# A change to a kernel

A Trainium2 kernel in raw Bass. Each change is traced through the code before it is run; then its result is given, and at the end why.

## The inputs

From the reference program:

~~~python
D_MODEL = 1024
BATCH = 1
SEQ = 512
DEPTH = 2
CTX_LEN = 256
GRID_W = 64
N_MOD = 6
RMS_EPS = 1e-6
NEG_INF = -1e30
D_POOL = D_MODEL // 2
POOL_WINDOWS = (2, 4, 8, 16)
D_POOL_GROUP = D_POOL // len(POOL_WINDOWS)
NA_HEAD_DIM = 64
D_NA = D_MODEL - D_POOL
NA_HEADS = D_NA // NA_HEAD_DIM
WIN_R = 8
WIN_C = 16
D_IN_EVEN = D_POOL + 3 * D_NA
RW_HEAD = 64
RW_HEADS = D_MODEL // RW_HEAD
DECAY_LORA = 64
AAA_LORA = 64
GATE_LORA = 128
GN_EPS = 64e-5
D_FF = 4 * D_MODEL
MEM_LEN = 256
HEAD_DIM = 64
N_CONV_GROUPS = 6
CONV_CH = N_CONV_GROUPS * HEAD_DIM
CONV_WIDTH = 31
N_Q_HEADS = 6
N_KV_HEADS = 2
SWA_Q = N_Q_HEADS * HEAD_DIM
SWA_KV = N_KV_HEADS * HEAD_DIM
WINDOW = 128
BLOCK = 128
N_MEM_HEADS = 4
MEM_W = N_MEM_HEADS * HEAD_DIM
D_MIX = CONV_CH + SWA_Q + MEM_W
D_IN = 2 * CONV_CH + SWA_Q + 2 * SWA_KV + MEM_W
D_FF_2 = 2816
ROPE_THETA = 10000.0
EPS = 1e-6
_drawn_inputs = setup_inputs
def setup_inputs(seed=0):
    out = dict(first_inputs(seed))
    for name, value in second_inputs(seed + 1).items():
        if name != "x":
            out[name + "_2"] = value
    return out
def setup_inputs(seed=0):
    import zlib
    import numpy as np
    out = dict(_drawn_inputs(seed))
    spreads = {}
    factors = {'ev_rpb': 8.0,
     'rw_w1': 8.0,
     'rw_w2': 8.0,
     'rw_a0': 3.79,
     'rw_a1': 4.809,
     'rw_a2': 4.802,
     'rw_kk': 3.08,
     'rw_lnb': 8.0,
     'ffn1_norm_2': 4.893,
     'mix_norm_2': 4.823,
     'conv_b_2': 2.883,
     'conv_ln_g_2': 4.988,
     'conv_ln_b_2': 5.543,
     'swa_q_norm_2': 8.0,
     'swa_k_norm_2': 8.0,
     'swa_sinks_2': 50.472,
     'mem_norm_2': 8.0,
     'mem_q_norm_2': 8.0,
     'mem_k_norm_2': 8.0,
     'ffn2_norm_2': 5.398}
    for name, (base, spread) in spreads.items():
        noise = np.random.default_rng([zlib.crc32(name.encode()), seed]).standard_normal(out[name].shape)
        drawn = base * np.exp(spread * noise) if base else spread * noise
        out[name] = jnp.asarray(drawn.astype(out[name].dtype))
    for name, factor in factors.items():
        out[name] = (out[name] * factor).astype(out[name].dtype)
    return out
~~~

## The kernel

This version passes the check below. Parts that the changes do not touch are left out, as marked.

~~~python
from collections import defaultdict, namedtuple
from contextlib import ExitStack
import numpy as np
import concourse.bass as bass
from concourse import mybir
P = 128
D = 1024
KD = D // P
LAT = 512
CTX = 256
TOK = LAT + CTX
FF1 = 4096
# ... lines 13 to 15 left out
C = 64
CHUNKS = TOK // C
# ... lines 18 to 21 left out
PANEL = KD * COLS
# ... lines 23 to 43 left out
def mlp_order(beside):
    for step, (kind, g) in enumerate(mlp_steps(len(FF1_GROUPS))):
# ... lines 46 to 59 left out
def units(order, sizes, wide=False):
    return [(at, item, c) for at, item in enumerate(order) for c in cuts(item, sizes, wide)]
# ... lines 62 to 176 left out
def pack_constants():
# ... lines 178 to 185 left out
    half = C // 2
    first = p[None, :] % C < half
    put("rotate", np.where(same & first & (p[:, None] == p[None, :] + half), -1.0, 0.0)
        + np.where(same & ~first & (p[:, None] == p[None, :] - half), 1.0, 0.0))
# ... lines 190 to 204 left out
    put("inv_freq", (10000.0 ** (-(2 * (p % half)).astype(np.float32) / C)).astype(np.float32)[:, None])
# ... lines 206 to 220 left out
def build_program(nc, panels, vecs, consts, x_in, c_in, mem_in, pool_w, bias, pos, window_in, out, x_save):
    npanels = panels.shape[0]
    with ExitStack() as ctx:
# ... lines 224 to 242 left out
        ps = ctx.enter_context(nc.psum_tensor("ps", [P, 8, 512], F32))
        def area(at, *shape):
            n = int(np.prod(shape))
            flat = arena[:, at:at + n]
# ... lines 247 to 249 left out
            return flat.rearrange(f"p ({names}) -> p {names}", **{"abcd"[i]: s for i, s in enumerate(shape)})
# ... lines 251 to 282 left out
        SUMS = 3
# ... lines 284 to 308 left out
        def half_rows(half, cut):
            return slice(cut.rows * half, cut.rows * (half + 1))
# ... lines 311 to 315 left out
        def right_parts(src, name, cut):
            at = RING0 + SUMS * PANEL
            n = KD // 2 * cut.side
            if cut.sub is None:
                return [area(at + (name - 1) * n, KD // 2, cut.side)[:, 0:cut.rows]]
            if name == 1:
                return [right_block(src, 0, 1, cut)]
            if name < 4:
                return [area(at + (name - 2) * n, KD // 2, cut.side)]
            return [area(at + 2 * n, 2, cut.side), rstd.rearrange("p (k m) -> p k m", m=cut.side)]
# ... lines 326 to 330 left out
        def product_right(src, name, cut):
            raw = {1: (0, 0), 2: (1, 0), 3: (1, 1)}
            if name in raw:
                parts = [right_block(src, *raw[name], cut)]
            else:
                parts = right_parts(src, {4: 4, 5: 1, 6: 2, 7: 3}[name], cut)
            return [part[:, k, :] for part in parts for k in range(part.shape[1])]
# ... lines 338 to 368 left out
        def even_pairs():
            pairs = []
            for ch in range(PAIRS // 2):
                for qt in range(TOK // P):
                    lat = qt < LAT // P
                    lo = 0 if lat else LAT
                    at = (7 - 2 * qt) * 64
                    pairs.append(dict(
                        q=qT[:, ch, qt * P:(qt + 1) * P], raw=kT[:, ch, LAT:TOK], biased=kT[:, ch, 0:LAT] if lat else None,
                        bias=[bias_sb[ch % 2][:, h, at:at + LAT] for h in range(2)] if lat else None, table=ch, sinks=None,
# ... lines 379 to 382 left out
        def conformer_pairs(l):
            pairs = []
            for ch in range(3):
                for qb in range(LAT // P):
                    lo = max(0, qb - 1)
                    n = (qb + 1 - lo) * P
                    pairs.append(dict(
                        q=q2[:, ch, qb * P:(qb + 1) * P], raw=None, biased=q2[:, 3, lo * P:(qb + 1) * P],
# ... lines 391 to 393 left out
            for ch in range(2):
                for qb in range(LAT // P):
                    pairs.append(dict(
                        q=q2[:, 4 + ch, qb * P:(qb + 1) * P], raw=mk2[:, ch, :], biased=None, bias=None, table=None, sinks=None,
# ... lines 398 to 400 left out
        def widths(pair):
            return [key.shape[1] if key is not None else 0 for key in (pair["biased"], pair["raw"])]
        def score_banks(pairs, scored):
            plan, last, side = [], {}, 0
            for pair in pairs:
                both = pair["raw"] is not None and pair["biased"] is not None
                use = {}
                for part in ("raw", "biased"):
                    if pair[part] is not None:
                        bank = (2 if part == "raw" else 0) if both else side
                        use[part] = (bank, last.get(bank, 0))
                        scored += 2
                        last[bank] = scored
                side = 0 if both else 2 - side
                plan.append(use)
            return plan
        def soft_at(i, h, what):
            o = 8 * (i % 2) + 4 * h + what
            return soft[:, o:o + 1]
        NEGMAX, SUM, SINK, RAWMAX = range(4)
        def turned_block(h, t):
            if h == 0:
                return ps[:, 4 + t // 4, (t % 4) * P:(t % 4 + 1) * P]
            return ps[:, 6, t * P:(t + 1) * P] if t < 4 else ps[:, 5, (t - 2) * P:(t - 1) * P]
        def turned_ps(h, w):
            lo = 4 * 512 if h == 0 else 6 * 512 - max(0, w - 512)
            return ps.rearrange("p a b -> p (a b)")[:, lo:lo + w]
        def turned_sb(i, h, w):
            return (turned_a[i % 2] if h == 0 else turned_b)[:, 0:w]
        def turned_tile(i, h, w, t):
            if h == 0:
                o = t * P
            else:
                o = (t - 4) * P if t >= 4 else max(0, w - 512) + t * P
            return (turned_a[i % 2] if h == 0 else turned_b)[:, o:o + P]
        SCORED_OF_CHUNK = 2 * (LAT // P) * 2 + 2 * (CTX // P)
        CONV_TILES, HEAD_TILES = 6, 6
        MIX_STEPS = CONV_TILES + HEAD_TILES + LAT // P
        POOL_CHANNEL = 2
        HEAD_ITEMS = {6: [0], 7: [1, 2], 8: [3], 9: [4], 10: [5], 11: [6], 12: [7]}
        ITEMS = 8
        ROPED = range(2, 6)
        def item(it):
            return mk2[:, it, :] if it < 2 else q2[:, it - 2, :]
        def item_width(it):
            return CTX if it < 2 else LAT
        def item_stat(it):
            return w_sb.rearrange("p a b -> p (a b)")[:, 8 * it:8 * it + 2 * (item_width(it) // P)]
        def stat_bank(it):
            return 4 + 3 * (it % 2)
        spread = reset[:, 0:LAT]
        def item_spread(it):
            return mem_r if it == 1 else spread[:, 0:item_width(it)]
        def spread_free(it):
            return {0: 0, 1: 0, 2: 1}.get(it, it)
        DVE_TAPS = {2: 4, 3: 6, 4: 6, 5: 7, 6: 7, 7: 3, 8: 3, 9: 3, 10: 3, 11: 3, 12: 3}
        POOL_TAPS = {6: 4, 7: 5, 8: 5, 9: 5, 10: 5, 11: 5, 12: 2}
        PAIR_TAPS = 2
        LN_MEAN, LN_CENTRE, LN_SQUARES, LN_VAR = 9, 10, 12, 13
        def tap_order():
            order = [(0, tap) for tap in range(10)]
            left = [[(0, tap) for tap in range(10, TAPS)], [(1, tap) for tap in range(TAPS)]]
            while left[0]:
                order += [left[0].pop(0), left[1].pop(0)]
            return order + left[1]
        TAP_ORDER = tap_order()
        def conv_sigmoid(c):
            return sig[:, c, :] if c < 2 else spread
        XX, MIX, MIX2 = Y, area(W0, KD, TOK), X
        K = area(W0 + UNIT, KD, TOK)
        V = area(X0, CHUNKS // 2, D)
        R = area(H0, KD, LAT)
        decay_in, a_in = area(H0 + KD * LAT, TOK), area(H0 + KD * LAT + TOK, TOK)
        gate_in = area(H0 + KD * LAT + 2 * TOK, LAT)
        LORA_SLOT = 3
        lora2 = area(RING0 + LORA_SLOT * PANEL, 3, D)
        k_sum = area(RING0 + LORA_SLOT * PANEL + 3 * D, LAT)
        y_pair = area(RING0 + LORA_SLOT * PANEL + 3 * D + LAT, LAT)
        GROUPS, SIZE = 3, 4
        state = sb("state", [P, 2, 2, C])
        omka = sb("omka", [P, KD])
        w_sb = sb("w", [P, 2, C])
        token_stat = w_sb[:, 1, 0:TOK // P]
        chunk_decay = sb("chunk_decay", [P, 2, CHUNKS, 2])
        RUN = CTX
        reset_mask, v_turned = reset[:, 0:RUN], reset[:, RUN:RUN + LAT]
        state_sum = sb("state_sum", [P, 2, C])
        soft = state_sum[:, 0, 0:16]
        BLOCK = CHUNKS * C
        LAT_CHUNKS = LAT // C
        KR = 2 * LAT + CTX
        bk = [area(Y0 + d * 2 * BLOCK, CHUNKS // 2, 4, C) for d in range(2)]
        kr_at = [[Y0 + 4 * BLOCK + (2 * par + d) * KR for d in range(2)] for par in range(2)]
        kr_lat = [[area(o, LAT_CHUNKS, 2, C) for o in pair] for pair in kr_at]
        kr_ctx = [[area(o + 2 * LAT, CTX_CHUNKS, C) for o in pair] for pair in kr_at]
        F0 = Y0 + 4 * BLOCK + 4 * KR
        f_kk = area(F0, CHUNKS, C)
        f_b = [area(F0 + (1 + d) * TOK, CHUNKS, C) for d in range(2)]
        f_k = [area(F0 + (3 + d) * TOK, CHUNKS, C) for d in range(2)]
        f_inv = [area(RING0 + d * TOK, CHUNKS, C) for d in range(2)]
        f_inc = area(RING0 + 2 * TOK, CHUNKS, C)
        SETS0 = RING0 + 3 * TOK
        SET = 2 * SIZE * (2 * P + 2 * C)
        bkn, uv, xt, bv = [], [], [], []
        for par in range(2):
            o = SETS0 + par * SET
            bkn.append([area(o + d * SIZE * P, SIZE, P) for d in range(2)])
            uv.append([area(o + (2 + d) * SIZE * P, SIZE // 2, 2, P) for d in range(2)])
            xt.append([area(o + 4 * SIZE * P + d * SIZE * C, SIZE // 2, 2, C) for d in range(2)])
            bv.append(area(o + 4 * SIZE * P + 2 * SIZE * C, 2, 2, SIZE // 2, C))
        CG0 = SETS0 + 2 * SET
        couple = [area(CG0 + d * 6 * SIZE * C, 3, 2, SIZE, C) for d in range(2)]
        X1 = CG0 + 12 * SIZE * C
        x_sb = [area(o, SIZE // 2, 2, C) for o in (F0 + 5 * TOK, X1)]
        lx_sb = [area(X1 + (1 + d) * SIZE * C, 2, SIZE // 2, C) for d in range(2)]
        out_panel = [area(W0 + UNIT, KD, COLS), area(F0, KD - 1, COLS)]
        out_last = area(RING0, COLS)
        assert (KD - 1) * COLS <= 5 * TOK and COLS <= 3 * TOK
        assert F0 + 5 * TOK + SIZE * C == Y0 + 2 * UNIT and X1 + 3 * SIZE * C == RING0 + 3 * PANEL
        chunked = lambda f: f.rearrange("p (c t) -> p c t", t=C)
        E_HALF = float(np.exp(-0.5))
        def half(h):
            return slice(C * h, C * h + C)
        def first_chunk(d, g):
            return ((LAT_CHUNKS, 0, SIZE), (LAT_CHUNKS, SIZE, 0))[d][g]
        def places(d, g):
            for q in range(SIZE // 2):
                for e in range(2):
                    yield q, e, 1 - e, first_chunk(d, g) + 2 * q + e
        def place(d, g, s):
            l = s if d == 0 else SIZE - 1 - s
            return l // 2, l % 2, 1 - l % 2, first_chunk(d, g) + l
        def kk_part(par, d, c, h):
            return kr_lat[par][d][half(h), c, 0, :] if c < LAT_CHUNKS else kr_ctx[par][d][half(h), c - LAT_CHUNKS, :]
        def blocks(d):
            first, second = slice(C // 2 * d, C // 2 * d + C // 2), slice(C // 2 * (1 - d), C // 2 * (1 - d) + C // 2)
            return first, second
        def shifted(at, part):
            return slice(at + part.start, at + part.stop)
        def level_mask(d, level):
            m = ccol("level_t" if d == 0 else "level", C * level, C).bitcast(I32)
            return m.unsqueeze(1).broadcast_to([P, SIZE, C])
        def both_banks(d):
            return ps[:, 2 * d:2 * d + 2, :]
        def flat(x):
            return x.rearrange("p a b -> p (a b)")
        def flat2(x):
            return x.rearrange("p a b c -> p (a b) c")
        def to_states(group):
            p, g = divmod(group, GROUPS)
            return (CHUNKS - 1) * p + SIZE * (g + 1) - (g == GROUPS - 1)
# ... lines 552 to 694 left out
        def _(sp):
# ... lines 696 to 722 left out
            def even_in():
                for j, tiles in enumerate((8, 8, 8, TOK // P)):
# ... lines 725 to 787 left out
        def _(pool):
# ... lines 789 to 826 left out
            def tables():
                pool.wait_ge(sem("x_chunk"), 4 * KD)
                pool.dma_start(pos_i.bitcast(I32), pos).then_inc(sem("pos"), 16)
                pool.dma_start(window, window_in).then_inc(sem("pos"), 16)
# ... lines 831 to 838 left out
        def _(pe):
# ... lines 840 to 916 left out
            def post(src, i, which):
# ... lines 918 to 921 left out
                for t in range(hi // P):
                    for j, c in enumerate((0, KD - 1)):
# ... lines 924 to 942 left out
            def attention(pairs, l):
# ... lines 944 to 961 left out
                for i in range(len(pairs) + 2):
                    if i < len(pairs):
                        pair = pairs[i]
                        for part in ("biased", "raw"):
                            if pair[part] is not None:
# ... lines 967 to 969 left out
                                for h in range(2):
                                    ins = pe.matmul(ps[:, bank + h, 0:pair[part].shape[1]], pair["q"][half(h)],
                                                    pair[part][half(h)], start=True, stop=True)
# ... lines 973 to 982 left out
                    if i >= 2:
# ... lines 984 to 989 left out
                        for t in range(w // P):
                            for h in range(2):
                                ins = pe.matmul(ps[half(h), 7, 0:P], pairs[j]["values"][h][t], turned_tile(j, h, w, t),
# ... lines 993 to 1002 left out
            def fill(count):
                for _ in range(count):
                    at = len(filled)
                    if at == 4 * (KD - 1):
                        return
                    m, k = divmod(at, KD - 1)
                    if at == 0:
# ... lines 1010 to 1016 left out
                    filled.append(at)
# ... lines 1018 to 1053 left out
            def mlp(segs, beside):
                ends = {}
                between = None
                for item in mlp_order(beside):
# ... lines 1058 to 1068 left out
                    for at, c in enumerate(fast):
                        if at == 0 and (part == 0 or item == ("up", 0, 1)):
# ... lines 1071 to 1148 left out
            def odd_in():
# ... lines 1150 to 1154 left out
                banks += [(2, a, b, ps[:, WIDE + j, :]) for j, (a, b) in enumerate(SEG2)]
# ... lines 1156 to 1181 left out
                for m, stop in enumerate((("norm", 0, 0), ("lora", 1, 0), ("lora", 1, 1), None)):
# ... lines 1183 to 1194 left out
            def prep(t, d, k):
                p, g = divmod(t, GROUPS)
                par, lat = t % 2, g > 0
                if k == 0:
# ... lines 1199 to 1202 left out
                    for q, e, pos, c in places(d, g):
                        o = (2 * q + pos) * C
                        for h in range(2):
                            ins = pe.matmul(ps[half(h), bank, o:o + C], bk[d][half(h), c // 2, 2 * e + pos, :],
# ... lines 1207 to 1210 left out
                    for q, e, pos, c in places(d, g):
                        o = (2 * q + pos) * 2 * C
                        for h in range(2):
                            right = flat(kr_lat[p % 2][d][half(h), c, :, :]) if lat else kk_part(p % 2, d, c, h)
                            ins = pe.matmul(ps[:, 2 * d + h, o:o + (2 * C if lat else C)],
                                            flat(bk[d][half(h), c // 2, 2 * e:2 * e + 2, :]), right, start=True, stop=True)
                    ins.then_inc(sem(f"big{d}"), one(f"big{d}"))
                elif k == 1:
# ... lines 1219 to 1221 left out
                    pe.wait_ge(sem(f"couple{d}"), t + 1)
                    pe.wait_ge(sem(f"v_ready{d}"), t + 1)
                    for q, e, pos, c in places(d, g):
                        rows = half(1 - pos)
                        for h in range(2):
                            ins = pe.matmul(ps[half(h), 2 * d + pos, q * C:(q + 1) * C], couple[d][rows, 0, h, 2 * q + pos, :],
                                            uv[par][d][rows, q, e, half(h)], start=True, stop=True)
                    ins.then_inc(sem(f"values{d}"), one(f"values{d}"))
                else:
                    level, part = divmod(k - 2, 3)
                    if part == 0:
# ... lines 1233 to 1236 left out
                        if level == 0:
                            bank = misc("turned", t, d)
                            for q, e, pos, c in places(d, g):
# ... lines 1240 to 1246 left out
                        pe.wait_ge(sem(f"z_ready{d}"), LEVELS * t + level + 2)
                        turn_inverse(t, d, ps[:, 2 * d + 1, 2 * P:4 * P])
            def turn_inverse(t, d, dest):
                for q in range(SIZE // 2):
                    ins = pe.transpose(dest[:, q * P:(q + 1) * P], flat(xt[t % 2][d][:, q, :, :]), ident)
                ins.then_inc(sem(f"x_turned{d}"), one(f"x_turned{d}"))
            def left_product(t, d, level):
                first, second = blocks(d)
                for q in range(SIZE // 2):
                    for pos in range(2):
                        for h in range(2):
                            left, right = couple[d][:, 0, h, 2 * q + pos, :], x_sb[d][:, q, h, :]
                            if level < LEVEL_STEPS - 1:
                                ins = pe.matmul(ps[half(h), 2 * d + pos, q * C:(q + 1) * C], left[half(pos), :], right[half(pos), :],
                                                start=True, stop=True)
                            else:
                                rows = shifted(C * pos, first)
                                ins = pe.matmul(ps[shifted(C * h, second), 2 * d + pos, q * C // 2:(q + 1) * C // 2],
                                                left[rows, second], right[rows, first], start=True, stop=True)
                ins.then_inc(sem(f"lx{d}"), one(f"lx{d}"))
            def right_product(t, d, level):
                first, second = blocks(d)
                for q in range(SIZE // 2):
                    for pos in range(2):
                        i = 2 * q + pos
                        for h in range(2):
                            left, right = lx_sb[d][:, pos, q, :], xt[t % 2][d][:, q, pos, :]
                            if level < LEVEL_STEPS - 1:
                                ins = pe.matmul(ps[half(h), 2 * d, 2 * P + i * C:2 * P + (i + 1) * C], left[half(h), :],
                                                right[half(h), :], start=True, stop=True)
                            else:
                                rows = shifted(C * h, second)
                                ins = pe.matmul(ps[shifted(C * h, first), 2 * d, 2 * P + i * C // 2:2 * P + (i + 1) * C // 2],
                                                left[rows, 0:C // 2], right[rows, second], start=True, stop=True)
                ins.then_inc(sem(f"z{d}"), one(f"z{d}"))
            def scan(t, s, part):
                p, g = divmod(t, GROUPS)
                par, step = t % 2, CHUNKS * p + SIZE * g + s
                buf = step % 2
                if part == 0:
                    pe.wait_ge(sem("state"), step + 1)
                    for d in range(2):
                        q, e, pos, c = place(d, g, s)
                        for h in range(2):
                            ins = pe.matmul(ps[half(h), 6, d * C:(d + 1) * C], kk_part(p % 2, d, c, h), state[half(h), buf, d, :],
                                            start=True, stop=True)
                    ins.then_inc(sem("from_state"), one("from_state"))
                elif part == 1:
                    pe.wait_ge(sem("residual"), step + 1)
                    for d in range(2):
                        if s == 0:
                            pe.wait_ge(sem(f"z_ready{d}"), LEVELS * (t + 1))
                        q, e, pos, c = place(d, g, s)
                        for h in range(2):
                            ins = pe.matmul(ps[half(pos), 6 + h, (4 + d) * C:(5 + d) * C], xt[par][d][half(h), q, pos, :],
                                            w_sb[half(h), d, :], start=True, stop=True)
                    ins.then_inc(sem("solved"), one("solved"))
                else:
                    pe.wait_ge(sem("update"), step + 1)
                    if s == 0:
                        for d in range(2):
                            pe.wait_ge(sem(f"bkn_ready{d}"), t + 1)
                    if s < SIZE - 1 or g < GROUPS - 1:
                        for d in range(2):
                            q, e, pos, c = place(d, g, s)
                            for h in range(2):
                                ins = pe.matmul(ps[half(h), 6, (2 + d) * C:(3 + d) * C], bkn[par][d][:, 2 * q + e, half(h)],
                                                uv[par][d][:, q, e, half(h)], start=True, stop=True)
                        ins.then_inc(sem("to_state"), one("to_state"))
# ... lines 1316 to 1325 stand in the diff
                    a, b = SEG2[d]
                    for side in range(2):
                        bank = misc("lora", p, side, i, d)
                        pe.matmul(ps[:, bank, 0:b - a], lora2[half(side), i, p * P:(p + 1) * P],
                                  (decay_in, a_in)[i][half(side), a:b], start=True, stop=True).then_inc(
                                      sem("lora_pe"), one("lora_pe"))
                elif what == "norm":
                    for j, (a, b) in enumerate(SEG2):
                        pe.wait_ge(sem("key_square"), 2 * p + j + 1)
                        bank = misc("norm", p, j)
                        pe.matmul(ps[:, bank, 0:b - a], head_ones, square[:, 0, a:b], start=True, stop=True).then_inc(
                            sem("key_norm"), one("key_norm"))
            def readout(p, what):
                if what == "centre":
                    pe.wait_ge(sem("y_read"), LAT_CHUNKS * (p + 1))
                    pe.matmul(ps[:, misc(what, p), :], head_ones, y_pair, start=True, stop=True).then_inc(
                        sem("ro_mean"), one("ro_mean"))
                elif what == "turn":
                    bank = misc(what, p)
                    for t in range(LAT // P):
                        ins = pe.transpose(ps[:, bank, t * P:(t + 1) * P], V[:, t, p * P:(p + 1) * P], ident)
                    ins.then_inc(sem("ro_v"), one("ro_v"))
                elif what == "bonus":
                    pe.wait_ge(sem("bonus_in"), p + 1)
                    pe.matmul(ps[:, misc(what, p), :], head_ones, R[:, p, :], start=True, stop=True).then_inc(
                        sem("ro_rk"), one("ro_rk"))
                elif what == "var":
                    pe.wait_ge(sem("ro_square"), p + 1)
                    pe.matmul(ps[:, misc(what, p), :], head_ones, square[:, 0, 0:LAT], start=True, stop=True).then_inc(
                        sem("ro_sum"), one("ro_sum"))
                elif what == "gate":
                    pe.matmul(ps[:, misc(what, p), :], lora2[:, 2, p * P:(p + 1) * P], gate_in, start=True, stop=True).then_inc(
                        sem("ro_gate"), one("ro_gate"))
            def mix_in(l):
                w = panel()
                columns(w, [0], H, SEGM, ready="h_dve")
                root(1)
                columns(w, [1], H, SEGM)
                for t in range(2):
                    accumulate(tile()[:, 0:CTX], lambda k: H[:, k, LAT + t * P:LAT + (t + 1) * P],
                               lambda k: w[:, k, CTX:2 * CTX])
                base = ITEMS * l
                for s in range(MIX_STEPS):
                    if s % 4 == 0:
                        w = panel()
                    if s < CONV_TILES + HEAD_TILES:
                        columns(w, [s % 4], H, SEG1, ready="h_dve" if s == 0 else None)
                    else:
                        rows(w, 0, P, H, [s % 4], 0)
                    for it in HEAD_ITEMS.get(s, ()):
                        pe.wait_ge(sem("head_square"), base + it + 1)
                        if base + it - 1 > 0:
                            pe.wait_ge(sem("head_var"), base + it - 1)
                        for t in range(item_width(it) // P):
                            ins = pe.matmul(ps[:, stat_bank(it), 2 * t:2 * t + 2], square[:, it % 2, t * P:(t + 1) * P],
                                            head_ones[:, 0:P:C], start=True, stop=True)
                        ins.then_inc(sem("head_sum"), one("head_sum"))
                    for it in HEAD_ITEMS.get(s - 1, ()):
                        pe.wait_ge(sem("head_spread"), base + it + 1)
                        if base + it > 0:
                            pe.wait_ge(sem("normed"), base + it)
                        for t in range(item_width(it) // P):
                            ins = pe.transpose(ps[:, 5, t * P:(t + 1) * P], item_spread(it)[:, t * P:(t + 1) * P], ident)
                        ins.then_inc(sem("head_turned"), one("head_turned"))
                    for it in HEAD_ITEMS.get(s - 2, ()):
                        if it in ROPED:
                            pe.wait_ge(sem("normed"), base + it + 1)
                            if n["rotated"] > 0:
                                pe.wait_ge(sem("rotated_read"), n["rotated"])
# ... lines 1395 to 1400 left out
        def _(act):
# ... lines 1402 to 1426 left out
            def norm_mod(i, which):
# ... lines 1428 to 1440 left out
                for c in range(KD):
                    act.wait_ge(sem("scaled"), more("scaled"))
                    for v, (a, b) in enumerate(((0, LAT), (LAT, TOK))):
# ... lines 1444 to 1496 left out
            def post(src, i, which):
                hi = TOK if i == 0 else LAT
                act.wait_ge(sem("gains"), 2 if i == 0 else 4)
                def scale_chunk(c):
                    act.wait_ge(sem("square"), n["sq"])
                    for v, (a, b) in enumerate(((0, LAT), (LAT, TOK))):
# ... lines 1503 to 1648 left out
            def prep(t, d, k):
                p, g = divmod(t, GROUPS)
                par = t % 2
                if k == 0:
# ... lines 1653 to 1656 left out
                    act.copy(flat2(xt[par][d]), unit).then_inc(sem(f"unit{d}"), one(f"unit{d}"))
                    tile0 = first_chunk(d, g) // 2
                    for e in range(2):
                        ins = act.copy(uv[par][d][half(e), :, e, :], V[half(e), tile0:tile0 + SIZE // 2, p * P:(p + 1) * P])
                    ins.then_inc(sem(f"v_ready{d}"), one(f"v_ready{d}"))
                elif k == 1:
# ... lines 1663 to 1665 left out
                    act.copy(bv[par][:, d, :, :, :].rearrange("p a b c -> p a (b c)"), both_banks(d)[:, :, 0:P]).then_inc(
                        sem(f"bv_ready{d}"), one(f"bv_ready{d}"))
                else:
# ... lines 1669 to 1680 left out
                    elif part == 1:
                        if level == 0:
                            bank, _ = MISC[("turned", t, d)]
                            act.wait_ge(sem(f"turned{d}"), t + 1)
                            act.copy(flat(bkn[par][d]), ps[:, bank, :]).then_inc(sem(f"bkn_ready{d}"), one(f"bkn_ready{d}"))
# ... lines 1686 to 1690 left out
            def scan(t, s, part):
                p, g = divmod(t, GROUPS)
                if part == 1:
                    act.wait_ge(sem("solved"), CHUNKS * p + SIZE * g + s + 1)
                    for d in range(2):
                        q, e, pos, c = place(d, g, s)
                        ins = act.copy(uv[t % 2][d][half(pos), q, e, :].rearrange("p (h v) -> p h v", h=2),
                                       ps[half(pos), 6:8, (4 + d) * C:(5 + d) * C])
                    ins.then_inc(sem("update"), one("update"))
# ... lines 1700 to 1730 left out
            def readout(p, what):
# ... lines 1732 to 1737 left out
                elif what == "squares":
                    act.wait_ge(sem("ro_centred"), p + 1)
                    act.activation(square[:, 0, 0:LAT], y_pair, ACT.Square).then_inc(sem("ro_square"), one("ro_square"))
# ... lines 1741 to 1788 left out
        def _(dve):
            n, more, one = counting()
            def settle(ins):
                ins.then_inc(sem("own"), one("own"))
                dve.wait_ge(sem("own"), n["own"])
# ... lines 1794 to 1863 left out
            def even_in():
                u, s0, s1 = pool_buf
                GAP = 8
                parts = ((0, LAT, GAP), (LAT, TOK, GAP + LAT + GAP))
                dve.wait_ge(sem("const_in"), 16)
                settle(dve.memset(u, 0.0))
                for g, w in enumerate(POOL_WINDOWS):
                    for a, b, o in parts:
# ... lines 1872 to 1881 left out
                    for a, b, o in parts:
                        ins = dve.tensor_scalar(diff[:, a:b], src[:, o - w // 2:o - w // 2 + b - a], 1.0 / w, None, ALU.mult)
                    settle(ins)
                    for a, b, o in parts:
# ... lines 1886 to 1888 left out
                    for a, b, o in parts:
# ... lines 1890 to 1911 left out
                    dve.wait_ge(sem("own"), n["last_tap", c])
                    ins = dve.scalar_tensor_tensor(conv_y[:, c, :], src, w, conv_y[:, c, :], ALU.mult, ALU.add)
                ins.then_inc(sem("own"), one("own"))
# ... lines 1915 to 1921 left out
                dve.wait_ge(sem("own"), max(n["last_tap", 0], n["last_tap", 1]))
# ... lines 1923 to 1934 left out
            def attention(pairs, l):
                base = n["unit"]
                def score(i):
# ... lines 1938 to 1941 left out
                    for part in banks[i]:
                        bank, _ = banks[i][part]
                        for h in range(2):
                            if i >= 2 and part == ("raw" if wr else "biased"):
                                dve.wait_ge(sem(f"flipped{h}"), base + i - 1)
                            S = probs[:, 2 * (i % 2) + h, :]
                            if part == "raw":
# ... lines 1949 to 2011 left out
                    dve.tensor_tensor(src[:, c, 0:hi], src[:, c, 0:hi], r, ALU.mult).then_inc(sem("own"), one("own"))
# ... lines 2013 to 2016 left out
                dve.wait_ge(sem("own"), count)
# ... lines 2018 to 2024 left out
            def mlp(segs, beside):
# ... lines 2026 to 2030 left out
                for at, item in enumerate(order):
# ... lines 2032 to 2036 left out
                    w = ring[SLOT[base + at]]
# ... lines 2038 to 2129 left out
            def next_unit(todo, base, total, source, item):
                if not todo:
                    return None
                at, following, c = todo[0]
                fresh = following[0:2] != item[0:2] or item == ("up", 0, 0)
                return dict(panel=base + at, left=total, cut=c, right=source(following) if fresh else None,
                            kept=c.sub is not None and following[0] == "up" and item != ("up", 0, 0))
            def right_sum(after, name, x, y, op, count=1):
                src, c = after["right"], after["cut"]
                lo = 0
                parts = right_parts(src, name, c)
                for i, part in enumerate(parts):
# ... lines 2142 to 2284 left out
            def swiglu(l, which):
# ... lines 2286 to 2295 left out
                for at, item in enumerate(order):
# ... lines 2297 to 2301 left out
                    w = ring[SLOT[base + at]]
# ... lines 2303 to 2306 left out
                    elif kind == "up":
                        seven(w, ffn_left, fast[0], after, corner, gated(g, part))
                        late.append((g, part))
                        if order[at + 1][0] == "down":
# ... lines 2311 to 2341 left out
            def odd_in():
# ... lines 2343 to 2360 left out
                def raw(dest, segs):
# ... lines 2362 to 2364 left out
                for j, (a, b) in enumerate(SEG2):
# ... lines 2366 to 2371 left out
                raw(square[:, 0, :], SEG2)
                mix(5, MIX2, LAT)
                raw(square[:, 1, :], SEG2)
                mix(3, MIX, TOK)
                raw(rstd[:, :], SEG1)
# ... lines 2377 to 2382 left out
                dve.wait_ge(sem("mix"), n["mix"])
                copies(R, range(4), SEG1)
                dve.wait_ge(sem("tile_free"), n["tile_free"])
                settle(dve.memset(reset_mask, 1.0))
                settle(dve.memset(chunked(reset_mask)[:, :, 0:1], 0.0))
                dve.wait_ge(sem("lora"), 3)
                dve.tensor_copy(stat[:, 15:16], reset[:, 0:1]).then_inc(sem("entered"), one("entered"))
                left = {("lora", 1, 1): [4], ("recip", 0, RECIPS - 1): [5], ("run", 0, 2): [6], ("k_sum", 0, 0): [7]}
                for step in EARLY:
                    feature(0, *step)
                    copies(R, left.get(step, []), SEG1)
                dve.wait_ge(sem("tile_free"), n["tile_free"])
            def each_chunk(m, count):
                return m.unsqueeze(1).broadcast_to([m.shape[0], count, m.shape[1]])
            def prep(t, d, k):
                p, g = divmod(t, GROUPS)
                par = t % 2
                z = flat2(xt[par][d])
                if k == 0:
                    bank, _ = MISC[("small", t, d)]
                    dve.wait_ge(sem(f"unit{d}"), t + 1)
                    dve.wait_ge(sem(f"small{d}"), t + 1)
                    dve.copy_predicated(z, level_mask(d, 0), chunked(ps[:, bank, 0:2 * P])).then_inc(
                        sem(f"z_ready{d}"), one(f"z_ready{d}"))
                    dve.wait_ge(sem(f"big{d}"), t + 1)
                    mask = ccol("gram_mask", 2 * C * d, 2 * C)
                    for h in range(2):
                        raw = ps[:, 2 * d + h, :].rearrange("p (c k t) -> p c k t", k=2, t=C)
                        if g > 0:
                            dest = couple[d][:, 0:2 + par:1 + par, h, :, :].rearrange("p k c t -> p c k t")
                            m = mask.rearrange("p (k t) -> p k t", k=2).unsqueeze(1).broadcast_to([P, SIZE, 2, C])
                            ins = dve.tensor_tensor(dest, raw, m, ALU.mult)
                        else:
                            ins = dve.tensor_tensor(couple[d][:, 0, h, :, :], raw[:, :, 0, :], each_chunk(mask[:, 0:C], SIZE), ALU.mult)
                    ins.then_inc(sem(f"couple{d}"), one(f"couple{d}"))
                elif k > 2 and (k - 2) % 3 == 1:
                    level = (k - 2) // 3
                    dve.wait_ge(sem(f"z{d}"), LEVEL_STEPS * t + level + 1)
                    if level < LEVEL_STEPS - 1:
                        ins = dve.copy_predicated(z, level_mask(d, level + 1), chunked(ps[:, 2 * d, 2 * P:4 * P]))
                    else:
                        first, second = blocks(d)
                        for h in range(2):
                            rows = shifted(C * h, first)
                            ins = dve.tensor_copy(z[rows, :, second],
                                                  ps[rows, 2 * d, 2 * P:3 * P].rearrange("p (c t) -> p c t", t=C // 2))
                    ins.then_inc(sem(f"z_ready{d}"), one(f"z_ready{d}"))
            def scan(t, s, part):
                p, g = divmod(t, GROUPS)
                par, at = t % 2, SIZE * g + s
                step = CHUNKS * p + at
                buf = step % 2
                if part == 0:
                    if at == 0:
                        dve.memset(state[:, buf, :, :], 0.0).then_inc(sem("state"), one("state"))
                    if s == 0:
                        for d in range(2):
                            dve.wait_ge(sem(f"bv_ready{d}"), t + 1)
                    i0, i1 = ((d * 2 + pos) * 2 + q for d in range(2) for q, e, pos, c in (place(d, g, s),))
                    each = bv[par].rearrange("p a b c t -> p (a b c) t")[:, i0:i1 + 1:i1 - i0, :]
                    dve.wait_ge(sem("from_state"), step + 1)
                    dve.tensor_tensor(w_sb[:, :, :], chunked(ps[:, 6, 0:P]), each, ALU.add).then_inc(
                        sem("residual"), one("residual"))
                elif part == 2:
                    if at < CHUNKS - 1:
                        dve.wait_ge(sem("state"), step + 1)
                        dve.wait_ge(sem("to_state"), more("to_state"))
                        total = state_sum[:, :, :]
                        settle(dve.tensor_tensor(total, chunked(ps[:, 6, P:2 * P]), state[:, buf, :, :], ALU.add))
                        decay = chunk_decay[:, p % 2, at, :].unsqueeze(2).broadcast_to([P, 2, C])
                        dve.tensor_tensor(state[:, 1 - buf, :, :], total, decay, ALU.mult).then_inc(sem("state"), one("state"))
                    if g > 0:
                        c0, c1 = (place(d, g, s)[3] for d in range(2))
                        y, raw = chunked(y_pair), chunked(ps[:, 7, 0:P])
                        dve.wait_ge(sem("y"), more("y"))
                        if g == 1:
                            dve.tensor_copy(y[:, c0:c1 + 1:c1 - c0, :], raw).then_inc(sem("y_read"), one("y_read"))
                        else:
                            dve.wait_ge(sem("y_read"), n["y_read"])
                            y = y[:, c1:c0 + 1:c0 - c1, :]
                            dve.tensor_tensor(y, y, raw[:, ::-1, :], ALU.add).then_inc(sem("y_read"), one("y_read"))
            def feature(p, what, d, i):
                if what == "norm":
                    for j, (a, b) in enumerate(SEG2):
                        bank, _ = MISC[("norm", p, j)]
                        dve.wait_ge(sem("key_norm"), 2 * p + j + 1)
                        dve.tensor_scalar(rstd[:, a:b], ps[:, bank, 0:b - a], 1e-24, None, ALU.max).then_inc(
                            sem("key_norm_read"), one("key_norm_read"))
                elif what == "recip":
                    dve.wait_ge(sem("key_root"), p + 1)
                    r = rstd[:, i * TOK // RECIPS:(i + 1) * TOK // RECIPS]
                    settle(dve.reciprocal(r, r))
                elif what == "kk":
                    settle(dve.scalar_tensor_tensor(flat(f_kk), K[:, p, :], vcol("kk", p), rstd[:, :], ALU.mult, ALU.mult))
                elif what == "run":
                    dve.wait_ge(sem("lora_act"), lora_count(p, 1, 0, d))
                    line = flat(f_inv[d])[:, i * RUN:(i + 1) * RUN]
                    if d == 1:
                        line = line[:, ::-1]
                    dve.tensor_tensor_scan(line, reset_mask, line, 0.0, ALU.mult, ALU.add).then_inc(
                        sem("running"), one("running"))
                elif what == "key":
                    dve.wait_ge(sem("rate_k"), 2 * p + d + 1)
                    settle(dve.tensor_tensor(flat(f_k[d]), flat(f_k[d]), K[:, p, :], ALU.mult))
                elif what == "rate":
                    settle(dve.scalar_tensor_tensor(f_b[d], f_kk, -1.0, f_b[d], ALU.mult, ALU.mult))
                elif what == "kr":
                    dve.wait_ge(sem("exponents"), 4 * p + 2 * d + 1)
                    to, of = (slice(1, C), slice(0, C - 1)) if d == 0 else (slice(0, C - 1), slice(1, C))
                    e = slice(0, 1) if d == 0 else slice(C - 1, C)
                    last = slice(C - 1, C) if d == 0 else slice(0, 1)
                    lat, ctx_ = slice(0, LAT_CHUNKS), slice(LAT_CHUNKS, CHUNKS)
                    if i == 0:
                        kk = kr_lat[p % 2][d][:, :, 0, :]
                        dve.tensor_tensor(kk[:, :, to], f_kk[:, lat, to], f_inc[:, lat, of], ALU.mult)
                        dve.tensor_copy(kk[:, :, e], f_kk[:, lat, e])
                    elif i == 1:
                        kk = kr_ctx[p % 2][d]
                        dve.tensor_tensor(kk[:, :, to], f_kk[:, ctx_, to], f_inc[:, ctx_, of], ALU.mult)
                        dve.tensor_copy(kk[:, :, e], f_kk[:, ctx_, e])
                        for at, part in ((slice(0, CTX_CHUNKS), ctx_), (slice(CTX_CHUNKS, CHUNKS), lat)):
                            whole = f_inc[:, part, last]
                            settle(dve.tensor_copy(chunk_decay[:, p % 2, at, d:d + 1], whole if d == 0 else whole[:, ::-1, :]))
                    else:
                        dve.tensor_tensor(kr_lat[p % 2][d][:, :, 1, :], chunked(R[:, p, :]), f_inc[:, lat, :], ALU.mult).then_inc(
                            sem("decayed"), one("decayed"))
                elif what == "k_sum":
                    settle(dve.tensor_tensor(k_sum, flat(f_k[0])[:, 0:LAT], flat(f_k[1])[:, 0:LAT], ALU.add))
                elif what == "bonus":
                    dve.scalar_tensor_tensor(R[:, p, :], k_sum, vcol("rk", p), R[:, p, :], ALU.mult, ALU.mult).then_inc(
                        sem("bonus_in"), one("bonus_in"))
                elif what == "bk":
                    dve.wait_ge(sem("exponents"), 4 * p + 2 * d + 2)
                    if p > 0:
                        dve.wait_ge(sem(f"bkn_ready{d}"), GROUPS * p)
                    inv = f_inv[d].rearrange("p (q e) t -> p q e t", e=2)
                    source = (f_b, f_k)[i][d].rearrange("p (q e) t -> p q e t", e=2)
                    ins = dve.tensor_tensor(bk[d][:, :, 1:3, :] if i == 0 else bk[d][:, :, 0:4:3, :], source, inv, ALU.mult)
                    if i == 1:
                        ins.then_inc(sem(f"keys{d}"), one(f"keys{d}"))
            def readout(p, what):
                if what == "centre":
                    bank, _ = MISC[("centre", p)]
                    dve.wait_ge(sem("y_read"), LAT_CHUNKS * (p + 1))
                    dve.wait_ge(sem("ro_mean"), p + 1)
                    dve.scalar_tensor_tensor(y_pair, ps[:, bank, :], -1.0 / C, y_pair, ALU.mult, ALU.add).then_inc(
                        sem("ro_centred"), one("ro_centred"))
# ... lines 2530 to 2544 left out
                elif what == "scale":
                    dve.wait_ge(sem("ro_centred"), p + 1)
                    settle(dve.scalar_tensor_tensor(y_pair, y_pair, vcol("lng", p), rstd[:, 0:LAT], ALU.mult, ALU.mult))
                elif what == "shift":
                    dve.wait_ge(sem("ro_bonus"), p + 1)
                    settle(dve.scalar_tensor_tensor(y_pair, y_pair, vcol("lnb", p), v_turned, ALU.add, ALU.add))
                elif what == "gate":
                    bank, _ = MISC[("gate", p)]
                    dve.wait_ge(sem("ro_gate"), p + 1)
                    dve.tensor_tensor(R[:, p, :], y_pair, ps[:, bank, :], ALU.mult).then_inc(sem("r_out"), one("r_out"))
            def tables():
                dve.wait_ge(sem("pos"), 32)
# ... lines 2557 to 2645 left out
def kernel(**inputs):
# ... lines 2647 to 2653 left out
    arrays = dict(
# ... lines 2655 to 2660 left out
        pos=_np.repeat(a["positions_2"].astype(_np.int32).reshape(1, LAT), P, 0),
# ... lines 2662 to 2671 left out
~~~

## The check

Each version is built for the chip and then run in the instruction-level simulator with its race detector on. The run must end, and the outputs must be finite and agree with the reference within bounds. A version can fail by a data race, a semaphore race, a deadlock, NaN or inf, wrong values, a read of memory that it has not written, or a refusal by the build. The simulator fills memory that was never written with NaN and refuses most reads of bytes that still belong to an earlier tile.

## Change 1, to the kernel above

~~~diff
--- before.py
+++ after.py
@@ -1316,10 +1316,14 @@
                     if g > 0:
                         for d in range(2):
                             q, e, pos, c = place(d, g, s)
-                            parts = [(state[half(h), buf, d, :], kr_lat[p % 2][d][half(h), c, 1, :]) for h in range(2)]
-                            parts += [(uv[par][d][:, q, e, half(h)], couple[d][:, 1 + par, h, 2 * q + pos, :]) for h in range(2)]
-                            for i, at in enumerate((2, 3, 0, 1) if d == 0 else range(4)):
-                                ins = pe.matmul(ps[half(at % 2), 7, d * C:(d + 1) * C], *parts[at], start=(i < 2), stop=(i > 1))
+                            for h in range(2):
+                                pe.matmul(ps[half(h), 7, d * C:(d + 1) * C], uv[par][d][:, q, e, half(h)],
+                                          couple[d][:, 1 + par, h, 2 * q + pos, :], start=(d == 0), stop=False)
+                        for d in range(2):
+                            q, e, pos, c = place(d, g, s)
+                            for h in range(2):
+                                ins = pe.matmul(ps[half(h), 7, d * C:(d + 1) * C], state[half(h), buf, d, :],
+                                                kr_lat[p % 2][d][half(h), c, 1, :], start=False, stop=(d == 1))
                         ins.then_inc(sem("y"), one("y"))
             def feature(p, what, d, i):
                 if what == "lora":
~~~

### Trace

1. Inventory. The single hunk is in the PE `scan`, `part == 2`, under `if g > 0`.
   - Old: for each `d`, four matmuls into `ps[half(h), 7, d*C:(d+1)*C]`. `d=0` ran uv, uv, state, state and `d=1` ran state, state, uv, uv, with `start` on the first two of each.
   - New, first loop: four uv×couple matmuls, `start=(d == 0), stop=False`.
   - New, second loop: four state×kr matmuls, `start=False, stop=(d == 1)`.
   - Touched: PSUM bank 7 columns 0:128; `uv`, `couple`, `state`, `kr_lat` as reads; semaphore `y`, still one increment.

2. Operands. Old `parts[2], parts[3]` were `(uv[par][d][:, q, e, half(h)], couple[d][:, 1 + par, h, 2 * q + pos, :])`, and `at % 2` gave h. The new first loop has the same pair with output `half(h)`. The stationary operand is 128×64, the moving operand 128×64, the output 64×64. The second loop has `state[half(h), buf, d, :]` and `kr_lat[p % 2][d][half(h), c, 1, :]`, as `parts[0], parts[1]` had. `q, e, pos, c` is recomputed with the right `d` in each loop: for g=1, s=0, `first_chunk(0,1)=0` gives d=0 q=0, e=0, pos=1, c=0; `first_chunk(1,1)=SIZE=4` gives d=1 l=3, q=1, e=1, pos=0, c=7. No index is stale.

3. Does `d=1` begin without `start` on bits left set by the previous step? The Trainium skill's PSUM page states that a start matmul clears the bits of the whole 2 KiB bank over the quadrants its output covers.
   - uv d0 h0, start: clears bank 7, quadrants 0-1; writes columns 0:64 and sets their bits.
   - uv d0 h1, start: the same for quadrants 2-3, leaving quadrants 0-1 alone.
   - uv d1 h0, no start: columns 64:128 of quadrants 0-1 are clear, so it overwrites.
   - uv d1 h1: overwrites in quadrants 2-3.
   - state d0 h0, h1, then d1 h0, h1: all bits set, so each adds.

   Every cell becomes uv term plus state term. Both `d=0` starts precede both `d=1` writes, because the `d` loop is outer. The result is the old sum; for `d=1` only the order of two addends changes.

4. Can another start fall inside the open group? `solved` writes `ps[half(pos), 6 + h, (4 + d) * C:(5 + d) * C]` with `start=True`, so at h=1 it clears bits in bank 7. It is issued in `part == 1`, before `update` of the same step is waited for. The eight y matmuls stand consecutively with no wait or call between them, and MATMULs complete in program order. The next `solved` comes after the group is finished, when a cleared bit changes no data.

5. Is the group closed before DVE reads? The last matmul per half is state d1, `stop=True`; d0's columns have no stop of their own. The Trainium skill says the stop flag has no observable effect, and the last matmul in each half's zero region carries it. `ins` is state d1 h1, the last of eight, so `y` certifies all. DVE waits `dve.wait_ge(sem("y"), more("y"))` before reading `ps[:, 7, 0:P]`; the number of increments per step remains one.

6. Does PE overwrite bank 7 while DVE reads the previous y? PE step n+1 passes `pe.wait_ge(sem("residual"), step + 1)` in part 1. DVE raises that in part 0, queued after its previous y read on a strict FIFO. The `update` wait then holds y matmuls until ACT has copied banks 6:8. The chain does not involve the order inside the hunk.

7. Lifetimes. State reads now come later in the group.
   - `state[buf]` is rewritten at step n+1 after DVE waits for that step's `to_state`, which PE issues after y of step n.
   - At a new p the memset hits buf 0 (12 chunks, even), last read at step 10, whose `y` DVE waited for.
   - `uv` and `couple` reads all finish no later in the sequence than before, so a reuse wait on them in the omitted ACT lines has no later reader to cover.
   - `kr_lat[p % 2]` is double-buffered by p and stays read inside the same `y` increment.

8. Do two row tiles collide? State h=0 uses rows 0-63 into quadrants 0-1 and h=1 rows 64-127 into quadrants 2-3. Back to back, st d0 h1 and st d1 h0 touch different quadrants. The uv matmuls use all 128 rows, so they do not share the array with a 64-row tile beside them. No conflict appears.

9. Weighing. No fault was found. The riskiest access is uv d1 with `start=False`; it is closed by `start=(d == 0)` on both halves issued just before it, clearing the full bank. Forecast: the run ends and values agree, differing only by fp32 rounding order.

Verdict before the run: it passes the check (chance of passing: 94 in 100).

### Result

The version passed the check. It also gave the right result on a Trainium2 chip.

## Why change 1 passed

A near version failed with a data race:

~~~text
PsumBankConflict: PSUM bank conflict (core 0): DVE READ(ps) and the earlier PE WRITE(ps) both use PSUM bank 6, partitions 0-31, and nothing orders them: the earlier instruction is PE instruction #3279 and engine DVE is only synchronized with PE instructions through #3274.
Prior Instruction I-4997 :  PE Matmult out=[dt.float32@ps_set+3456:[[4096, 64], [1, 64]]] in=[dt.float32@arena_set+15424:[[47104, 64], [1, 64]], dt.float32@state_set:[[256, 64], [1, 64]]] start_tensor_calc=False stop_tensor_calc=True tile_size=(64, 64) tile_position=(0, 0) 
[cut]
~~~

From that version to this one:

~~~diff
--- before.py
+++ after.py
@@ -478,5 +478,4 @@
         y_pair = area(RING0 + LORA_SLOT * PANEL + 3 * D + LAT, LAT)
         GROUPS, SIZE = 3, 4
-        Y_COL = 6 * C
         state = sb("state", [P, 2, 2, C])
         omka = sb("omka", [P, KD])
@@ -1319,11 +1318,11 @@
                             q, e, pos, c = place(d, g, s)
                             for h in range(2):
-                                pe.matmul(ps[half(h), 6 + d, Y_COL:Y_COL + C], uv[par][d][:, q, e, half(h)],
-                                          couple[d][:, 1 + par, h, 2 * q + pos, :], start=True, stop=False)
+                                pe.matmul(ps[half(h), 7, d * C:(d + 1) * C], uv[par][d][:, q, e, half(h)],
+                                          couple[d][:, 1 + par, h, 2 * q + pos, :], start=(d == 0), stop=False)
                         for d in range(2):
                             q, e, pos, c = place(d, g, s)
                             for h in range(2):
-                                ins = pe.matmul(ps[half(h), 6 + d, Y_COL:Y_COL + C], state[half(h), buf, d, :],
-                                                kr_lat[p % 2][d][half(h), c, 1, :], start=False, stop=True)
+                                ins = pe.matmul(ps[half(h), 7, d * C:(d + 1) * C], state[half(h), buf, d, :],
+                                                kr_lat[p % 2][d][half(h), c, 1, :], start=False, stop=(d == 1))
                         ins.then_inc(sem("y"), one("y"))
             def feature(p, what, d, i):
@@ -2459,5 +2458,5 @@
                     if g > 0:
                         c0, c1 = (place(d, g, s)[3] for d in range(2))
-                        y, raw = chunked(y_pair), ps[:, 6:8, Y_COL:Y_COL + C]
+                        y, raw = chunked(y_pair), chunked(ps[:, 7, 0:P])
                         dve.wait_ge(sem("y"), more("y"))
                         if g == 1:
~~~

The riskiest point is where y is accumulated while DVE is still taking the state update. PE raises `to_state` and goes straight on to the eight y matmuls. DVE, released by that increment, reads `chunked(ps[:, 6, P:2 * P])`. Nothing orders this read against the y writes, so they must use another bank. The PSUM skill page gives the rule: two engines must not use the same bank and quadrant at once, even at different columns. `ps[half(h), 7, d * C:(d + 1) * C]` puts y in bank 7.

The near version used `6 + d` and `Y_COL`. Its printed offset 3456 is 6*512 + 384, so the write is bank 6 at `Y_COL` = 6*64. The 64-row state operand at offset 0 of `state_set`, on tile position (0, 0), makes #3279 the d=0, h=0 state product. Counting back over four uv matmuls gives #3274, likely the last `to_state` matmul. The DVE read is likely the `state_sum` add, since the message prints only `DVE READ(ps)`.

Putting both directions in bank 7 makes the flags matter. `start=(d == 0)` clears each half's bits before any d=1 write, so d=1 first overwrites and the state products then add. A start on d=1 would clear the d=0 bits before its state product (not run).

The trace in hindsight. The forecast was right. Step 3 decides the values: both halves are cleared before d=1 writes, so every later product lands correctly. The risk shown by the near version was missed: step 6 checks only DVE's bank 7 read and ACT's copy of banks 6:8, and no step pairs the y matmuls with DVE's read of bank 6 after `to_state`.

Step 4 is false in "no wait or call between them": `place(d, g, s)` is called in the second loop, though it emits no instruction.

Step 8's claim that 128-row uv matmuls "do not share the array" with a 64-row tile is a guess. Step 6's "queued after its previous y read" rests on the left-out order of the scan parts. The simulator and chip runs showed no fault from either.

To carry over. When PSUM accumulations are regrouped or moved, check the new bank against reads that another engine may still be making after an earlier semaphore, and check that no start clears the shared bank, in the quadrants of a group, between that group's first write there and its last product.
